# A change to a kernel

A Trainium2 kernel in raw Bass. Each change is traced through the code before it is run; then its result is given, and at the end why.

## The inputs

From the reference program:

~~~python
D_MODEL = 1024
BATCH = 1
SEQ = 256
DEPTH = 2
D_INNER = 2 * D_MODEL
SSM_WIDTH = D_INNER // 2
RET_WIDTH = D_INNER - SSM_WIDTH
SSM_HEAD_DIM = 64
SSM_HEADS = SSM_WIDTH // SSM_HEAD_DIM
SSM_GROUPS = 2
SSM_STATE = 128
CONV_K = 4
CONV_DIM = SSM_WIDTH + 2 * SSM_GROUPS * SSM_STATE
SSM_CHUNK = 128
RET_HEADS = 4
RET_V_DIM = RET_WIDTH // RET_HEADS
RET_QK_DIM = RET_V_DIM // 2
RET_CHUNK = 128
ROPE_BASE = 10000.0
D_FF = 2816
IN_PROJ_DIM = SSM_WIDTH + CONV_DIM + SSM_HEADS + 2 * RET_HEADS * RET_QK_DIM + 2 * RET_WIDTH
NORM_EPS = 1e-6
kernel_name = "hybrid_ssd_retention_macaron_sandwich"
_drawn_inputs = setup_inputs
def setup_inputs(seed: int = 0) -> dict:
    key = jax.random.key(seed)
    ks = iter(jax.random.split(key, 32))
    f32 = jnp.float32
    L = DEPTH
    def normal(shape, scale):
        return jax.random.normal(next(ks), shape, f32) * scale
    def gain(shape):
        return 1.0 + 0.02 * jax.random.normal(next(ks), shape, f32)
    x = jax.random.normal(next(ks), (BATCH, SEQ, D_MODEL), f32)
    positions = jnp.broadcast_to(jnp.arange(SEQ, dtype=jnp.int32)[None], (BATCH, SEQ))
    dt0 = jnp.exp(jax.random.uniform(next(ks), (L, SSM_HEADS), f32, math.log(1e-3), math.log(1e-1)))
    dt_bias = dt0 + jnp.log(-jnp.expm1(-dt0))
    a_log = jnp.log(jax.random.uniform(next(ks), (L, SSM_HEADS), f32, 1.0, 16.0))
    return {
        "x": x,
        "positions": positions,
        "ffn1_pre_norm": gain((L, D_MODEL)),
        "ffn1_w_in": normal((L, D_MODEL, 2 * D_FF), D_MODEL ** -0.5),
        "ffn1_w_out": normal((L, D_FF, D_MODEL), D_FF ** -0.5),
        "ffn1_post_norm": gain((L, D_MODEL)),
        "mix_pre_norm": gain((L, D_MODEL)),
        "mix_w_in": normal((L, D_MODEL, IN_PROJ_DIM), D_MODEL ** -0.5),
        "conv_w": normal((L, CONV_K, CONV_DIM), CONV_K ** -0.5),
        "conv_b": normal((L, CONV_DIM), 0.02),
        "dt_bias": dt_bias,
        "a_log": a_log,
        "d_skip": gain((L, SSM_HEADS)),
        "ssm_norm": gain((L, SSM_WIDTH)),
        "ret_norm": gain((L, RET_WIDTH)),
        "mix_w_out": normal((L, D_INNER, D_MODEL), D_INNER ** -0.5),
        "mix_post_norm": gain((L, D_MODEL)),
        "ffn2_pre_norm": gain((L, D_MODEL)),
        "ffn2_w_in": normal((L, D_MODEL, 2 * D_FF), D_MODEL ** -0.5),
        "ffn2_w_out": normal((L, D_FF, D_MODEL), D_FF ** -0.5),
        "ffn2_post_norm": gain((L, D_MODEL)),
    }
def setup_inputs(seed=0):
    import zlib
    import numpy as np
    out = dict(_drawn_inputs(seed))
    spreads = {}
    factors = {'ffn1_post_norm': 3.091,
     'd_skip': 17.175,
     'ssm_norm': 15.224,
     'ret_norm': 24.391,
     'ffn2_pre_norm': 4.165,
     'ffn2_post_norm': 16.487,
     'conv_b': 3.868,
     'mix_post_norm': 3.1,
     'a_log': 4.164}
    for name, (base, spread) in spreads.items():
        noise = np.random.default_rng([zlib.crc32(name.encode()), seed]).standard_normal(out[name].shape)
        drawn = base * np.exp(spread * noise) if base else spread * noise
        out[name] = __import__('jax').numpy.asarray(drawn.astype(out[name].dtype))
    for name, factor in factors.items():
        out[name] = (out[name] * factor).astype(out[name].dtype)
    return out
~~~

## The kernel

This version passes the check below. Parts that the changes do not touch are left out, as marked.

~~~python
from contextlib import ExitStack
import concourse.bass as bass
from concourse import mybir
F32 = mybir.dt.float32
F32R = mybir.dt.float32r
I32 = mybir.dt.int32
ACT = mybir.ActivationFunctionType
ALU = mybir.AluOpType
P = 128
L = 2
D = 1024
KD = D // P
T = 2
# ... lines 14 to 17 left out
KF = FF // P
XBC = 1536
# ... lines 20 to 25 stand in the diff
MIX_UNITS = 11
MIX_CHUNKS = 2 * MIX_UNITS + 2 * KD // 2
# ... lines 28 to 32 left out
C_ID, C_LE, C_GT, C_DM, C_QD, C_KD, C_IF, C_SUM = 0, 128, 256, 384, 896, 1408, 1412, 1476
N_CONST = C_SUM + HEADS
CUR_PRE = {"f1": 0, "m": 8, "f2": 16}
CUR_SSM, CUR_RET, CUR_CW, CUR_CB, CUR_DTB, CUR_NA, CUR_DS, N_CUR = 24, 32, 40, 88, 100, 116, 132, 148
# ... lines 37 to 53 left out
class Steps:
    def __init__(self, sem, known):
        self.sem, self.known, self.names, self.ahead = sem, known, [], 0
    def ahead_of_loop(self, name, last=False):
        if self.known is None:
            return 1
        to = len(self.known) if last else self.known[name]
        add, self.ahead = to - self.ahead, to
# ... lines 62 to 66 left out
    def at(self, name, l):
        if self.known is None:
            return l * 1 + 1
        if name in EARLY:
            l = l - 1
        return l * len(self.known) + (len(self.known) + self.known[name])
    def last(self, names):
# ... lines 74 to 83 left out
WORK += [("sc0", "dve", "P0"), ("xT2", "act", "xT2"), ("sc1", "dve", "P1"), ("xT3", "act", "xT3")]
WORK += [("cb", "dve", "cb"), ("bT", "act", "bT"), ("dsum", "act", "ed"), ("df00", "act", "E00"),
# ... lines 86 to 100 stand in the diff
    late = ORDER.index("yT0")
    return 4 + i % 4 if i < late else 4 + i % 2
# ... lines 103 to 112 left out
def trunk(nc, a, known):
    with ExitStack() as ctx:
        def sb(name, shape, dt=F32, stack=ctx):
            return stack.enter_context(nc.sbuf_tensor(name, shape, dt))
        def sem(name):
            return ctx.enter_context(nc.semaphore(name))
        ps = ctx.enter_context(nc.psum_tensor("ps", [P, 8, 512], F32))
        raw = sb("raw", [P, RING, CW])
        w_hi = sb("w_hi", [P, RING, CW], F32R)
        w_lo = sb("w_lo", [P, RING, CW], F32R)
# ... lines 123 to 144 left out
        with ExitStack() as ffn_only:
            h_hi = sb("h_hi", [P, KF, T * P], F32R, ffn_only)
            h_lo = sb("h_lo", [P, KF, T * P], F32R, ffn_only)
            gate = sb("gate", [P, 2, UW], F32, ffn_only)
            hh = sb("hh", [P, 2, UW], F32, ffn_only)
# ... lines 150 to 155 stand in the diff
            kT = sb("kT", [P, RH, T * P], F32, under_y)
            bcf = sb("bcf", [P, 4, T * P], F32, under_y)
# ... lines 158 to 160 left out
        y_hi = sb("y_hi", [P, KD, T * P], F32R)
        y_lo = sb("y_lo", [P, KD, T * P], F32R)
        ys = sb("ys", [P, T, D])
        vr = sb("vr", [P, T, D])
        kdt = sb("kdt", [P, RH, P])
        qdT = qT[:, :, P:2 * P]
# ... lines 167 to 178 stand in the diff
        gv = sb("gv", [P, T, RH])
        grs = sb("grs", [P, T, RH])
        bcf_flat = bc[:, :, :, :].rearrange("p i l h -> p (i l h)")
        ident = const[:, C_ID:C_ID + P]
# ... lines 183 to 193 stand in the diff
        post_w_in = sem("post_w_in")
# ... lines 195 to 203 left out
        setup_pool = sem("setup_pool")
# ... lines 205 to 208 left out
        S = {}
        for e in ("pe", "act", "dve", "pool"):
# ... lines 211 to 216 stand in the diff
            return l * LAYER_CHUNKS + BASE[s] + c + 1 + ahead
        def slot_of(s, c):
            return (BASE[s] + c) % RING
        def wait_steps(eng, l, needs):
            for st in S.values():
                names = [n for s_, n in needs if s_ is st]
                if names:
# ... lines 224 to 230 stand in the diff
            def chunk(s, l, c, halves, i=None):
                slot = slot_of(s, c)
                wait_apart(lo_done, chunk_value(s, l, c) + by(i, 4))
                for h, (dst, src) in enumerate(halves):
                    sp.dma_start(dst, src).then_inc(raw_landed[slot], 16)
# ... lines 236 to 240 left out
            def gate_up(s, l, w, c, i=None):
                u, kh = c // 2, c % 2
                dst = raw[:, slot_of(s, c), :].rearrange("p (k g n) -> p k g n", k=4, g=2)
                halves = []
# ... lines 245 to 248 left out
            def down(s, l, w, first, j, i=None):
                c = first + j
                dst = raw[:, slot_of(s, c), :].rearrange("p (k n) -> p k n", k=2)
                halves = []
# ... lines 253 to 269 left out
            def mixer(l):
                for c in range(2 * MIX_UNITS):
                    u, kh = c // 2, c % 2
                    dst = raw[:, slot_of("m", c), :].rearrange("p (k n) -> p k n", k=4)
                    halves = []
# ... lines 275 to 279 left out
                wait_apart(PE.sem, PE.at("ss1", l))
# ... lines 281 to 287 left out
            for t in range(T):
                sp.wait_ge(DV.sem, DV.at(f"f2 res{t}", L - 1))
                sp.dma_start(a["out"][0, t * P:(t + 1) * P, :], x[:, t, :]).then_inc(stored, 16)
            sp.wait_ge(stored, 32)
# ... lines 292 to 297 stand in the diff
                               a[n].rearrange("l (k p) -> (l k) p", p=P)).then_inc(norm_rows_in, 16)
# ... lines 299 to 306 left out
            for l in range(L):
                pool.dma_start(dtw_raw[:, l * KD * HEADS:(l + 1) * KD * HEADS].rearrange("p (k h) -> p k h", k=KD),
                               a["mix_w_in"][l, :, DT0:DT0 + HEADS].rearrange("(k p) h -> p k h", p=P)).then_inc(param_in, 16)
            pool.wait_ge(setup_pool, 1)
            def wait_apart(sem_, value):
                pool.wait_ge(sem_, value)
                pool.sem_inc(pool_waited, 1)
            def inv_root(l, name, j, src, waits, scale, eps, n=1, srct=None, mst=None, out=None, ahead=False):
# ... lines 315 to 329 left out
            def op(l, name, ins):
                ins.then_inc(PO.sem, PO.tick(name))
                return name
# ... lines 333 to 377 left out
            def rotate(l, q, t, par_):
                wait_apart(DV.sem, DV.at(f"rot {q}{t}", l))
# ... lines 380 to 382 left out
                if t == 1:
                    wait_apart(PE.sem, PE.at(f"{q}T0", l))
# ... lines 385 to 388 left out
            def bcast_heads(tile, t, n0=0, n=HEADS):
                return tile[:, t * HEADS + n0:t * HEADS + n0 + n].unsqueeze(2).broadcast_to([P, n, HP])
            def x_heads(tile):
                return tile.rearrange("p (h d) -> p h d", d=HP)
# ... lines 393 to 402 stand in the diff
                phases(l)
# ... lines 404 to 417 left out
                wait_apart(AC.sem, AC.at("xT3", l))
# ... lines 419 to 421 left out
                wait_apart(PE.sem, PE.at("sc1", l))
                op(l, "qdT", pool.tensor_tensor(
                    qdT, qdT, const[:, C_QD:C_QD + RH * P].rearrange("p (h d) -> p h d", h=RH), ALU.mult))
                wait_apart(AC.sem, AC.at("ed", l))
                mine(l, "xdt0")
                op(l, "xde", pool.tensor_tensor(x_heads(xde[:, :]), x_heads(xdt[:, 0, :]), bcast_heads(ed, 0), ALU.mult))
# ... lines 428 to 435 stand in the diff
                decays(l, 1, 3, 7)
                for t in range(T):
                    inv_root(l, f"gn{t}", 0, None, [(DV, f"mv{t}")], 1.0, 1e-5, RH,
# ... lines 439 to 449 left out
        def _(act):
            act.wait_ge(setup_pool, 1)
# ... lines 452 to 457 stand in the diff
                            + 32 * ((BASE[s] + c) // RING + 1))
                act.wait_ge(weights_used, chunk_value(s, l, c) + by(i, 4))
                act.activation(w_hi[:, slot, :], raw[:, slot, :], ACT.Copy).then_inc(hi_done, 1)
            def wait(st, name, l):
                act.wait_ge(st.sem, st.at(name, l))
            def postsq(l, s, t):
                b = 2 + 4 * t
                wait(PE, f"{s} acc{t}", l)
                act.activation(tmp2[:, t, :], ps[:, b:b + 2, :].rearrange("p a n -> p (a n)"), ACT.Square,
# ... lines 467 to 481 stand in the diff
                        col = CUR_PRE[s] + kk
                        ins = act.activation(u_hi[:, kk, t * P:(t + 1) * P], ps[:, 4 + 2 * t + b, k * P:(k + 1) * P],
                                             ACT.Copy, scale=cur[:, col:col + 1])
                    name = f"{s} uhi{t}{b}"
                    ins.then_inc(AC.sem, AC.ahead_of_loop(name) if ahead else AC.tick(name))
            def silu(s, l, m, i=None):
# ... lines 488 to 490 left out
                if m in (0, 2):
                    wait(PO, f"{s} pre{t}", l)
# ... lines 493 to 541 left out
            def mixer(l):
                def cell(m, s="m"):
                    act.wait_ge(PE.sem, PE.at(f"cell{m}", l))
                def done(name, ins):
                    ins.then_inc(AC.sem, AC.tick(name))
                def item(name):
                    wait(PE, name, l)
                    return ps[:, work_bank(name), :]
# ... lines 550 to 629 left out
                wait(PE, "dsum", l)
# ... lines 631 to 641 left out
                decay_exp(1, 0)
                for g in range(GROUPS):
# ... lines 644 to 654 stand in the diff
                sp_(18)
                gate_silu("z", 2)
# ... lines 657 to 677 left out
                    sp_(n)
# ... lines 679 to 686 stand in the diff
            presq(0, "f1", 0, ahead=True)
            with act.Fori(0, L) as l:
                enter_rest(l, "f1")
                ffn("f1", l)
                wait(PO, "phases", l)
# ... lines 692 to 701 left out
        def _(dve):
            dve.sem_inc(lo_done, RING)
# ... lines 704 to 706 left out
            def split(s, l, c, i=None):
                slot = slot_of(s, c)
                dve.wait_ge(hi_done, chunk_value(s, l, c) + by(i, 4))
                dve.tensor_tensor(w_lo[:, slot, :], raw[:, slot, :], w_hi[:, slot, :].bitcast(F32),
                                  ALU.subtract).then_inc(lo_done, 1)
            def wait(st, name, l):
                dve.wait_ge(st.sem, st.at(name, l))
            def done(name, ins):
                ins.then_inc(DV.sem, DV.tick(name))
            def chain(name, l, ins):
                ins.then_inc(DV.sem, DV.tick(name))
                dve.wait_ge(DV.sem, DV.at(name, l))
            def residual(l, s, n, t):
                b = 2 + 4 * t
                wait(PO, f"{s} post{t}", l)
                dve.wait_ge(post_w_in, l * 48 + 16 * (n + 1))
                chain(f"{s} scaled{t}", l, dve.scalar_tensor_tensor(
                    tmp2[:, t, :], ps[:, b:b + 2, :].rearrange("p a n -> p (a n)"), rstd[:, t:t + 1], post_w[:, :],
                    ALU.mult, ALU.mult))
# ... lines 726 to 733 stand in the diff
                        col = CUR_PRE[s] + kk
                        ins = dve.scalar_tensor_tensor(
                            u_lo[:, kk, t * P:(t + 1) * P], ps[:, 4 + 2 * t + b, k * P:(k + 1) * P],
                            cur[:, col:col + 1], u_hi[:, kk, t * P:(t + 1) * P].bitcast(F32), ALU.mult, ALU.subtract)
                    if ahead:
                        ins.then_inc(DV.sem, DV.ahead_of_loop(f"{s} ulo{t}{b}", last=b == 1))
                    else:
                        done(f"{s} ulo{t}{b}", ins)
            def product(s, l, m, i=None):
# ... lines 743 to 745 left out
                if m in (0, 2):
                    wait(PO, f"{s} pre{t}", l)
                dve.scalar_tensor_tensor(hh[:, m % 2, :], ps[:, m % 4, UW:2 * UW], rstd[:, 2 + t:3 + t],
                                         gate[:, m % 2, :], ALU.mult, ALU.mult).then_inc(h_ready, 1)
# ... lines 750 to 793 left out
            def mixer(l):
                def item(name):
                    wait(PE, name, l)
                    return ps[:, work_bank(name), :]
# ... lines 798 to 814 left out
                def softplus():
                    b = item("dtT")
                    for t in range(T):
                        o = slice(t * HEADS, (t + 1) * HEADS)
                        ins = dve.scalar_tensor_tensor(dtr[:, o], b[:, o], rstd[:, 2 + t:3 + t],
# ... lines 820 to 822 left out
                def softplus2():
                    wait(AC, "ex", l)
                    chain("dmx", l, dve.tensor_scalar(dmx, dtr, 0.0, None, ALU.max))
                    chain("sp0", l, dve.tensor_scalar(z1, ex, 2.0, None, ALU.add))
                    chain("sp1", l, dve.reciprocal(z1, z1))
                    chain("sp2", l, dve.tensor_tensor(z1, z1, ex, ALU.mult))
                    chain("sp3", l, dve.tensor_tensor(z2, z1, z1, ALU.mult))
                    chain("sp4", l, dve.tensor_scalar(zq, z2, 1.0 / 15, None, ALU.mult))
                    for n in (13, 11, 9, 7, 5, 3):
                        chain(f"zq{n}", l, dve.scalar_tensor_tensor(zq, zq, 1.0 / n, z2, ALU.add, ALU.mult))
                    chain("sp5", l, dve.scalar_tensor_tensor(zq, zq, 1.0, z1, ALU.add, ALU.mult))
                    chain("dt", l, dve.scalar_tensor_tensor(dt, zq, 2.0, dmx, ALU.mult, ALU.add))
# ... lines 835 to 840 stand in the diff
                    chain(f"xr {m}", l, dve.tensor_tensor(
                        src.rearrange("p (f n) -> p f n", f=2), ps[:, m % 4, :].rearrange("p (f n) -> p f n", f=2),
                        rrow[:, :].unsqueeze(1).broadcast_to([P, 2, T * P]), ALU.mult))
                    for tap in range(3, -1, -1):
                        for f in range(2):
# ... lines 846 to 852 left out
                            else:
                                ins = dve.scalar_tensor_tensor(o[:, sh:256], s_[:, 0:256 - sh], w, o[:, sh:256],
# ... lines 855 to 901 left out
                def gated(a_, i):
                    t, half = i % 2, i // 2
# ... lines 904 to 908 left out
                def ssm_norm(t):
                    wait(PO, f"ssm rs{t}", l)
                    done(f"yn{t}", dve.tensor_scalar(ys[:, t, :], ys[:, t, :], rstd[:, 4 + t:5 + t], None, ALU.mult))
                def yT(a_, j):
                    wait(AC, f"{a_}T{j}", l)
                    b = ps[:, work_bank(f"{a_}T{j}"), :]
                    for kk in range(2):
                        k = 2 * j + kk
                        hi, lo, col = (y_hi, y_lo, CUR_SSM) if a_ == "y" else (u_hi, u_lo, CUR_RET)
                        ins = dve.scalar_tensor_tensor(lo[:, k, :], b[:, kk * 256:(kk + 1) * 256],
                                                       cur[:, col + k:col + k + 1], hi[:, k, :].bitcast(F32),
                                                       ALU.mult, ALU.subtract)
                    done(f"{a_}T{j}", ins)
                def sp_(n):
                    if 4 <= n + 2 < MIX_CHUNKS:
# ... lines 924 to 929 stand in the diff
                rotate("q", 0, 0, None)
# ... lines 931 to 937 left out
                sp_(4)
# ... lines 939 to 945 stand in the diff
                scores(0)
                conv(7, [(PE, "xT1")])
                sp_(8)
# ... lines 949 to 954 stand in the diff
                done("cb", dve.tensor_tensor(
                    mcb[:, :, :, :].rearrange("p c g n -> p (c g) n"), item("cb").rearrange("p (a n) -> p a n", a=4),
                    le.unsqueeze(1).broadcast_to([P, 4, P]), ALU.mult))
                wait(DV, "cb", l)
# ... lines 959 to 1008 left out
                yT("r", 3)
# ... lines 1010 to 1017 stand in the diff
                wait(DV, "f1 ulo11", l)
                wait(PE, "param T", l)
                done("cur next", dve.tensor_copy(cur[:, 0:8], ps[:, 5, bass.ds(l * 8 + 8, 8)]))
# ... lines 1021 to 1034 left out
                end_layer(l)
        @block.tensor
# ... lines 1037 to 1042 stand in the diff
                pe.wait_ge(st.sem, st.at(name, l))
            def three(out, s_hi, s_lo, m_hi, m_lo, start, stop, release=False):
# ... lines 1045 to 1049 left out
            def norm_transpose(l, s, t, ahead=False):
                pe.wait_ge(x_in[t], 16)
                if not ahead:
# ... lines 1053 to 1058 stand in the diff
                    name = f"{s} normT{t}{b}" if b == 0 else f"{s} normT{t}"
                    ins.then_inc(PE.sem, PE.ahead_of_loop(name, last=b == 1) if ahead else PE.tick(name))
            def after_unit(n):
                return n == 0 or n == 3 or (n >= 4 and n % 2 == 0)
            def cell(s, l, n, i=None):
                u, t = cell_place(n)
                c0, bank, last = 2 * u, n % 4, t == 1
# ... lines 1066 to 1071 stand in the diff
                    for k in range(4):
                        kk = 4 * kh + k
                        cols = slice(k * 512, (k + 1) * 512)
# ... lines 1075 to 1080 left out
            def down(s, l, first, j, tts, stat, last, nj):
                c = first + j
                slot = slot_of(s, c)
                pe.wait_ge(lo_done, chunk_value(s, l, c, RING))
                for k in range(2):
                    kt = 2 * j + k
                    hi, lo, kk = stat(kt)
# ... lines 1088 to 1104 left out
                    ins.then_inc(PE.sem, PE.tick(f"{s} acc{t}"))
            def ffn(s, l, then):
# ... lines 1107 to 1114 stand in the diff
                    pe.wait_ge(h_ready, ffn_value(s, l, m, 4) + by(i, 4))
# ... lines 1116 to 1121 left out
                if s == "f1":
                    pe.wait_ge(norm_rows_in, 16 * 7)
                    wait(DV, "f1 ulo01", l)
                    pe.transpose(ps[:, 5, 0:104], rows[:, :], ident[0:104, 0:104])
                    pe.transpose(ps[:, 5, 104:200], rows_w[:, :], ident[0:96, 0:96]).then_inc(PE.sem, PE.tick("param T"))
# ... lines 1127 to 1150 left out
            def mixer(l):
                def work(name):
                    before = work_before(name)
                    need = [(S[before[1]], before[2])] if before else []
                    b = ps[:, work_bank(name), :]
                    kind, last = name[:2], None
                    if name == "rr":
                        wait_steps(pe, l, need + [(PO, "m pre1")])
                        for t in range(T):
                            last = pe.matmul(b[:, t * P:(t + 1) * P], rstd[:, 2 + t:3 + t].broadcast_to([P, P]), ident,
                                             start=True, stop=True)
                    elif name == "dt":
                        wait_steps(pe, l, need + [(DV, "dtw lo")])
                        for k in range(KD):
                            for u_ in (u_hi, u_lo):
                                last = pe.matmul(b[0:2 * HEADS, 0:T * P], dtw[:, k, :], u_[:, k, :],
                                                 start=k == 0 and u_ is u_hi, stop=k == KD - 1 and u_ is u_lo)
                    elif name == "dtT":
                        wait_steps(pe, l, need + [(AC, "dtf")])
                        for t in range(T):
                            last = pe.matmul(b[:, t * HEADS:(t + 1) * HEADS], dtf[:, t, :],
                                             const[0:2 * HEADS, C_SUM:C_SUM + HEADS], start=True, stop=True)
                    elif kind in ("qT", "kT"):
                        t = int(name[2])
                        wait_steps(pe, l, need + [(PO, f"rot {name[0]}{t}")])
                        for h in range(RH):
                            last = pe.transpose(b[:, h * P:(h + 1) * P],
                                                tmp[:, 2 + "qk".index(name[0]), h * P:(h + 1) * P], ident)
                    elif kind == "xT":
                        m = 4 + int(name[2])
                        wait_steps(pe, l, need + [(AC, f"silu {m}")])
                        for t in range(T):
                            for f in range(2):
                                last = pe.transpose(b[:, (2 * t + f) * P:(2 * t + f + 1) * P],
                                                    tmp[:, m % 2, f * 256 + t * P:f * 256 + (t + 1) * P], ident)
                    elif kind == "sc":
# ... lines 1187 to 1189 left out
                        for h in range(RH):
                            last = pe.matmul(b[:, h * P:(h + 1) * P], kT[:, h, cs], qT[:, h, cs], start=True, stop=True)
                    elif name == "cb":
                        wait_steps(pe, l, need + [(AC, "silu 9")])
                        for c in range(T):
                            cs = slice(c * P, (c + 1) * P)
                            for g in range(GROUPS):
                                o = (c * GROUPS + g) * P
                                last = pe.matmul(b[:, o:o + P], bcf[:, g, cs], bcf[:, GROUPS + g, cs], start=True, stop=True)
                    elif name == "bT":
                        wait_steps(pe, l, need + [(AC, "silu 8")])
                        for g in range(GROUPS):
                            last = pe.transpose(b[:, g * P:(g + 1) * P], bcf[:, g, 0:P], ident)
                    elif name == "dsum":
                        wait_steps(pe, l, need + [(DV, "da")])
                        pe.matmul(b[:, 0:HEADS], gt, da[:, 0:HEADS], start=True, stop=True)
# ... lines 1206 to 1214 stand in the diff
                            qq = 2 * g + q
                            own = [(DV, f"M{c}{qq}")]
                            wait_steps(pe, l, own if q else need + own + [(PO, f"xdt{c}")])
                            for h in range(4):
                                o = (4 * q + h) * HP
                                hd = g * 512 + o
                                last = pe.matmul(b[:, o:o + HP], em[:, qq % 2, h, :], xdt[:, c, hd:hd + HP],
                                                 start=True, stop=True)
                            if q == 0:
                                last.then_inc(PE.sem, PE.tick(name + "h"))
                    elif kind == "ss":
                        g = int(name[2])
                        wait_steps(pe, l, need + [(AC, "bT"), (PO, "xde")])
                        last = pe.matmul(b, btok[:, g, :], xde[:, g * 512:(g + 1) * 512], start=True, stop=True)
                    elif kind == "yx":
                        g = int(name[2])
                        wait_steps(pe, l, need + [(AC, f"ss{g}")])
                        last = pe.matmul(b, bcf[:, GROUPS + g, P:2 * P], state[:, g, :], start=True, stop=True)
                    elif kind == "rs":
                        i = int(name[2])
                        wait_steps(pe, l, need + [(PO, "kdt"), (AC, f"v{2 * i}")])
                        for h in range(2):
                            hd = 2 * i + h
                            last = pe.matmul(b[:, h * RV:(h + 1) * RV], kdt[:, hd, :], vr[:, 0, hd * RV:(hd + 1) * RV],
                                             start=True, stop=True)
                    elif kind in ("r0", "r1"):
                        c, half = int(name[1]), int(name[2])
# ... lines 1242 to 1245 left out
                        for h in range(2):
                            hd = 2 * half + h
                            o = b[:, h * RV:(h + 1) * RV]
                            last = pe.matmul(o, pr[:, c, hd, :], vr[:, c, hd * RV:(hd + 1) * RV], start=True, stop=c == 0)
                            if c == 1:
                                last = pe.matmul(o, qdT[:, hd, :], rstate[:, hd, :], start=False, stop=True)
                    elif kind in ("yT", "rT"):
                        j = int(name[2])
                        src = ys if kind == "yT" else vr
                        wait_steps(pe, l, need + [(DV, f"yn{t}" if kind == "yT" else f"g{2 * (j // 2) + t}")
                                                  for t in range(T)])
                        for kk in range(2):
                            for t in range(T):
                                k = 2 * j + kk
                                o = (2 * kk + t) * P
                                last = pe.transpose(b[:, o:o + P], src[:, t, k * P:(k + 1) * P], ident)
# ... lines 1262 to 1269 stand in the diff
                    u, t = cell_place(m)
                    if kind in "xb":
                        half = m % 2
                        pe.wait_ge(lo_done, chunk_value("m", l, 2 * u + 1, RING))
# ... lines 1274 to 1292 left out
                for j in range(4):
                    wait(DV, f"yT{j}", l)
# ... lines 1295 to 1297 left out
                            work(f"rT{2 * j + i}")
# ... lines 1299 to 1304 stand in the diff
                ffn("f2", l, "f1")
# ... lines 1306 to 1309 left out
def constants(np):
# ... lines 1311 to 1321 left out
    c[0:2 * HEADS, C_SUM:C_SUM + HEADS] = np.tile(np.eye(HEADS), (2, 1))
# ... lines 1323 to 1341 left out
~~~

## The check

Each version is built for the chip and then run in the instruction-level simulator with its race detector on. The run must end, and the outputs must be finite and agree with the reference within bounds. A version can fail by a data race, a semaphore race, a deadlock, NaN or inf, wrong values, a read of memory that it has not written, or a refusal by the build. The simulator fills memory that was never written with NaN and refuses most reads of bytes that still belong to an earlier tile.

## Change 1, to the kernel above

~~~diff
--- before.py
+++ after.py
@@ -20,6 +20,7 @@
 HEADS, HP, GROUPS = 16, 64, 2
 RH, RK, RV = 4, 128, 256
 EPS = 1e-6
+WARM = (8, 16)
 RING = 4
 CW = 4 * 512
 FFN_CHUNKS = 2 * UNITS + KF // 2
@@ -86,15 +87,15 @@
          ("df01", "act", "E01"), ("df02", "act", "E02"),
          ("df03", "act", "E03"), ("yi00", "dve", "y00"), ("df10", "act", "E10"), ("yi01", "dve", "y01"),
          ("ss0", "act", "ss0"), ("ss1", "act", "ss1"), ("df11", "act", "E11"),
-         ("rs0", "act", "rs0"), ("rs1", "act", "rs1"), ("df12", "act", "E12"), ("yi10", "dve", "y10"),
-         ("yx0", "dve", "yx0"), ("df13", "act", "E13"), ("r00", "dve", "rn00"), ("r01", "dve", "rn01"),
+         ("df12", "act", "E12"), ("yi10", "dve", "y10"), ("yx0", "dve", "yx0"), ("df13", "act", "E13"),
+         ("rs0", "act", "rs0"), ("rs1", "act", "rs1"), ("r00", "dve", "rn00"), ("r01", "dve", "rn01"),
          ("yi11", "dve", "y11"), ("yx1", "dve", "yx1"), ("r10", "dve", "rn10"), ("r11", "dve", "rn11")]
 WORK += [(f"yT{j}", "dve", f"yT{j}") for j in range(4)] + [(f"rT{j}", "dve", f"rT{j}") for j in range(4)]
 ORDER = [w[0] for w in WORK]
 AFTER = {"rr": 3, "dt": 3, "qT0": 3, "kT0": 3, "dtT": 3, "qT1": 4, "kT1": 5, "xT0": 5, "xT1": 6, "sc0": 7, "xT2": 7, "sc1": 8,
-         "xT3": 8, "cb": 10, "bT": 10, "dsum": 10, "df00": 10, "df01": 11, "df02": 11, "df03": 12,
-         "yi00": 12, "df10": 12, "yi01": 13, "ss0": 13, "ss1": 13, "df11": 13, "rs0": 14, "rs1": 14,
-         "df12": 14, "yi10": 15, "yx0": 15, "df13": 15, "r00": 15, "r01": 16, "yi11": 16, "yx1": 16,
+         "xT3": 8, "cb": 11, "bT": 11, "dsum": 11, "df00": 12, "df01": 12, "df02": 13, "df03": 13,
+         "yi00": 13, "df10": 14, "yi01": 14, "ss0": 14, "ss1": 14, "df11": 14, "rs0": 15, "rs1": 15,
+         "df12": 15, "yi10": 15, "yx0": 15, "df13": 15, "r00": 16, "r01": 16, "yi11": 16, "yx1": 16,
          "r10": 17, "r11": 17, "yT0": 19, "yT1": 19, "yT2": 20, "yT3": 20}
 def work_bank(name):
     i = ORDER.index(name)
@@ -150,6 +151,7 @@
             turn = sb("turn", [P, 7, T * 64], F32, ffn_only)
             tmpp = sb("tmpp", [P, 10, T * 64], F32, ffn_only)
             first_rows = sb("first_rows", [L * KD, P], F32, ffn_only)
+            zeros = sb("zeros", [P, 512], mybir.dt.bfloat16, ffn_only)
             unused = sb("unused", [P, 1], F32, ffn_only)
         with ExitStack() as under_y:
             qT = sb("qT", [P, RH, T * P], F32, under_y)
@@ -167,12 +169,17 @@
         xdt = sb("xdt", [P, T, D])
         xde = post_w
         state = sb("state", [P, GROUPS, 512])
+        with ExitStack() as under_rstate:
+            uda1 = sb("uda1", [P, 2, 4, P], F32R, under_rstate)
         rstate = sb("rstate", [P, RH, RV])
-        uda = sb("uda", [P, 2, 4, P])
-        dtf = uda[0:2 * HEADS, 0, 0:T, :]
+        uda0 = sb("uda0", [P, 2, 4, P], F32R)
+        gt_r = sb("gt_r", [P, P], F32R)
         em = sb("em", [P, 2, 4, P])
+        dtf = em[0:2 * HEADS, 0, 0:T, :]
         pr = sb("pr", [P, T, RH, P])
         dts = sb("dts", [P, 10, T * HEADS])
+        da_hi = sb("da_hi", [P, T * HEADS], F32R)
+        da_lo = sb("da_lo", [P, T * HEADS], F32R)
         dtr, nab, ex, z1, z2, zq, dt, da, ed, dmx = (dts[:, i, :] for i in range(10))
         bn = sb("bn", [P, T, RH, 6])
         mv = sb("mv", [P, T, RH, 2])
@@ -183,11 +190,13 @@
         le = const[:, C_LE:C_LE + P]
         gt = const[:, C_GT:C_GT + P]
         x_in = [sem(f"x_in{t}") for t in range(T)]
+        x_in_half = sem("x_in_half")
         ident_in = sem("ident_in")
         norm_rows_in = sem("norm_rows_in")
         const_in = sem("const_in")
         param_in = sem("param_in")
         raw_landed = [sem(f"raw_landed{i}") for i in range(RING)]
+        half_hi = sem("half_hi")
         hi_done = sem("hi_done")
         lo_done = sem("lo_done")
         weights_used = sem("weights_used")
@@ -211,6 +220,8 @@
             S[e] = Steps(sem(f"{e}_steps"), known and known[e])
         PE, AC, DV, PO = S["pe"], S["act"], S["dve"], S["pool"]
         block = ctx.enter_context(nc.Block())
+        def uda(i, part):
+            return (uda0, uda1)[i % 2][:, part, :, :]
         def ffn_value(f, l, n, ahead=0):
             return l * (2 * CELLS) + (f == "f2") * CELLS + n + 1 + ahead
         def chunk_value(s, l, c, ahead=0):
@@ -224,7 +235,7 @@
                     eng.wait_ge(st.sem, st.at(st.last(names), l))
         @block.sync
         def _(sp):
-            sp.dma_start(x[:, 0, :], a["x"][0, 0:P, :]).then_inc(x_in[0], 16)
+            sp.dma_start(x[:, 0, 0:D // 2], a["x"][0, 0:P, 0:D // 2]).then_inc(x_in[0], 16)
             def wait_apart(sem_, value):
                 sp.wait_ge(sem_, value)
                 sp.sem_inc(sp_waited, 1)
@@ -292,6 +303,7 @@
         @block.gpsimd
         def _(pool):
             pool.memset(neg_half[:, :], -0.5).then_inc(setup_pool, 1)
+            pool.memset(zeros[:, :], 0.0).then_inc(setup_pool, 1)
             names = ["ffn1_pre_norm", "mix_pre_norm", "ffn2_pre_norm", "ssm_norm", "ret_norm"]
             for i, n in enumerate(names):
                 pool.dma_start(rows[16 * i:16 * i + 16, :],
@@ -393,10 +405,11 @@
             def decays(l, c, q, i):
                 if i >= 2:
                     wait_apart(PE.sem, PE.at(f"df{(i - 2) // 4}{(i - 2) % 4}", l))
-                wait_apart(DV.sem, DV.at("da", l))
-                d = da[:, c * HEADS + 4 * q:c * HEADS + 4 * q + 4].unsqueeze(2).broadcast_to([P, 4, P])
-                op(l, f"uda{c}{q}", pool.tensor_tensor(
-                    uda[:, i % 2, :, :], le.unsqueeze(1).broadcast_to([P, 4, P]), d, ALU.mult))
+                wait_apart(DV.sem, DV.at("da lo", l))
+                for part, tile in enumerate((da_hi, da_lo)):
+                    d = tile[:, c * HEADS + 4 * q:c * HEADS + 4 * q + 4].bitcast(F32).unsqueeze(2).broadcast_to([P, 4, P])
+                    op(l, f"uda{c}{q}" + " lo" * part, pool.tensor_tensor(
+                        uda(i, part), le.unsqueeze(1).broadcast_to([P, 4, P]), d, ALU.mult))
             inv_root(0, "f1 pre0", 2, None, [(AC, "f1 presq0")], 1.0 / D, EPS, ahead=True)
             with pool.Fori(0, L) as l:
                 pre(l, "f1", 1)
@@ -428,8 +441,8 @@
                 skip = cur[:, CUR_DS:CUR_DS + HEADS].unsqueeze(2).broadcast_to([P, HEADS, HP])
                 op(l, "skip0", pool.tensor_tensor(x_heads(ys[:, 0, :]), x_heads(ys[:, 0, :]), skip, ALU.mult))
                 decays(l, 1, 0, 4)
+                decays(l, 1, 1, 5)
                 op(l, "xdt1", pool.tensor_tensor(x_heads(xdt[:, 1, :]), x_heads(ys[:, 1, :]), bcast_heads(dt, 1), ALU.mult))
-                decays(l, 1, 1, 5)
                 mine(l, "xdt1")
                 op(l, "skip1", pool.tensor_tensor(x_heads(ys[:, 1, :]), x_heads(ys[:, 1, :]), skip, ALU.mult))
                 decays(l, 1, 2, 6)
@@ -452,6 +465,7 @@
             act.activation(unused[:, :], neg_half[:, 0:1], ACT.Silu).then_inc(setup_act, 1)
             act.dma_start(const[:, 0:P], a["const"][:, 0:P]).then_inc(ident_in, 16)
             act.dma_start(first_rows[:, :], a["ffn1_pre_norm"].rearrange("l (k p) -> (l k) p", p=P)).then_inc(ident_in, 16)
+            act.dma_start(x[:, 0, D // 2:], a["x"][0, 0:P, D // 2:]).then_inc(x_in_half, 16)
             def split(s, l, c, i=None):
                 slot = slot_of(s, c)
                 act.wait_ge(raw_landed[slot], l * (32 * LAYER_CHUNKS // RING) + by(i, 32)
@@ -467,15 +481,17 @@
                                accum_out=ssq[:, t:t + 1]).then_inc(AC.sem, AC.tick(f"{s} postsq{t}"))
             def presq(l, s, t, ahead=False):
                 act.wait_ge(x_in[t], 16)
-                if not ahead:
+                if ahead:
+                    act.wait_ge(x_in_half, 16)
+                else:
                     before, lb = {"f1": ("f2", l - 1), "m": ("f1", l), "f2": ("m", l)}[s]
                     wait(DV, f"{before} res{t}", lb)
                 act.activation(tmp2[:, t, :], x[:, t, :], ACT.Square, accum_out=ssq[:, 2 + t:3 + t]).then_inc(
                     AC.sem, AC.ahead_of_loop("f1 presq0", last=True) if ahead else AC.tick(f"{s} presq{t}"))
-            def norm_hi(l, s, t, ahead=False):
+            def norm_hi(l, s, t, ahead=False, halves=(0, 1)):
                 if (s, t) == ("f1", 0) and not ahead:
                     wait(DV, "cur next", l - 1)
-                for b in range(2):
+                for b in halves:
                     wait(PE, f"{s} normT{t}{b}" if b == 0 else f"{s} normT{t}", l)
                     for k in range(4):
                         kk = 4 * b + k
@@ -644,11 +660,11 @@
                     done(f"ss{g}", act.copy(state[:, g, :], item(f"ss{g}")))
                 sp_(15)
                 decay_exp(1, 1)
-                for i in range(2):
-                    done(f"rs{i}", act.copy(rstate[:, 2 * i:2 * i + 2, :].rearrange("p h n -> p (h n)"), item(f"rs{i}")))
                 decay_exp(1, 2)
                 sp_(16)
                 decay_exp(1, 3)
+                for i in range(2):
+                    done(f"rs{i}", act.copy(rstate[:, 2 * i:2 * i + 2, :].rearrange("p h n -> p (h n)"), item(f"rs{i}")))
                 gate_silu("z", 0)
                 sp_(17)
                 gate_silu("z", 1)
@@ -679,8 +695,12 @@
             act.wait_ge(setup_pe, 1)
             act.copy(cur[:, 0:8], ps[:, 0, 0:8]).then_inc(setup_act, 1)
             act.wait_ge(setup_act, 2)
-            norm_hi(0, "f1", 0, ahead=True)
-            split("f1", 0, 0)
+            norm_hi(0, "f1", 0, ahead=True, halves=[0])
+            act.wait_ge(raw_landed[0], 32)
+            for h in range(2):
+                act.activation(w_hi[:, 0, h * CW // 2:(h + 1) * CW // 2], raw[:, 0, h * CW // 2:(h + 1) * CW // 2],
+                               ACT.Copy).then_inc(hi_done if h else half_hi, 1)
+            norm_hi(0, "f1", 0, ahead=True, halves=[1])
             act.dma_start(x[:, 1, :], a["x"][0, P:2 * P, :]).then_inc(x_in[1], 16)
             split("f1", 0, 1)
             split("f1", 0, 2)
@@ -726,8 +746,8 @@
                 if t == 1:
                     dve.sem_inc(post_w_free, 1)
                 done(f"{s} res{t}", dve.tensor_tensor(x[:, t, :], x[:, t, :], tmp2[:, t, :], ALU.add))
-            def norm_lo(l, s, t, ahead=False):
-                for b in range(2):
+            def norm_lo(l, s, t, ahead=False, halves=(0, 1)):
+                for b in halves:
                     wait(AC, f"{s} uhi{t}{b}", l)
                     for k in range(4):
                         kk = 4 * b + k
@@ -835,6 +855,8 @@
                     chain("da", l, dve.scalar_tensor_tensor(
                         da.rearrange("p (t h) -> p t h", t=T), dt.rearrange("p (t h) -> p t h", t=T), -1.0,
                         na[:, :].unsqueeze(1).broadcast_to([P, T, HEADS]), ALU.mult, ALU.mult))
+                    chain("da hi", l, dve.tensor_copy(da_hi[:, :], da))
+                    done("da lo", dve.tensor_tensor(da_lo[:, :], da, da_hi[:, :].bitcast(F32), ALU.subtract))
                 def conv(m, free):
                     wait_steps(dve, l, [(PE, f"cell{m}")] + free)
                     src = tmp[:, 2 + m % 2, :]
@@ -924,6 +946,7 @@
                         split("m", l, n + 2)
                 dve.wait_ge(param_in, N_PARAM)
                 dt_in = dtw_raw[:, bass.ds(l * (KD * HEADS), KD * HEADS)].rearrange("p (k h) -> p k h", k=KD)
+                done("gt_r", dve.tensor_copy(gt_r[:, :], gt))
                 chain("dtw hi", l, dve.tensor_copy(dtw[:, :, 0:HEADS], dt_in))
                 done("dtw lo", dve.tensor_tensor(dtw[:, :, HEADS:], dt_in, dtw[:, :, 0:HEADS].bitcast(F32), ALU.subtract))
                 sp_(0)
@@ -939,7 +962,6 @@
                 conv(4, [(PO, "rot k1"), (PE, "qT1"), (AC, "rr")])
                 sp_(5)
                 conv(5, [(PE, "kT1")])
-                softplus2()
                 sp_(6)
                 conv(6, [(PE, "xT0")])
                 sp_(7)
@@ -949,6 +971,7 @@
                 conv(8, [(PE, "xT2")])
                 sp_(9)
                 conv(9, [(PE, "xT3")])
+                softplus2()
                 scores(1)
                 sp_(10)
                 sp_(11)
@@ -1010,8 +1033,14 @@
                 for n in range(24, MIX_CHUNKS - 2):
                     sp_(n)
             dve.wait_ge(setup_act, 2)
-            norm_lo(0, "f1", 0, ahead=True)
-            for c in range(3):
+            norm_lo(0, "f1", 0, ahead=True, halves=[0])
+            for h in range(2):
+                half = slice(h * CW // 2, (h + 1) * CW // 2)
+                dve.wait_ge(hi_done if h else half_hi, 1)
+                ins = dve.tensor_tensor(w_lo[:, 0, half], raw[:, 0, half], w_hi[:, 0, half].bitcast(F32), ALU.subtract)
+            ins.then_inc(lo_done, 1)
+            norm_lo(0, "f1", 0, ahead=True, halves=[1])
+            for c in range(1, 3):
                 split("f1", 0, c)
             with dve.Fori(0, L) as l:
                 enter_rest(l, "f1")
@@ -1037,6 +1066,9 @@
         def _(pe):
             pe.sem_inc(weights_used, RING - 1)
             pe.sem_inc(hT_filled, 2)
+            pe.wait_ge(setup_pool, 2)
+            for _i in range(WARM[0]):
+                pe.matmul(ps[:, 7, :], zeros[:, 0:P], zeros[:, :], start=True, stop=True)
             pe.wait_ge(ident_in, 32)
             pe.transpose(ps[:, 0, 0:16], first_rows[:, :], ident[0:16, 0:16]).then_inc(setup_pe, 1)
             def wait(st, name, l):
@@ -1053,6 +1085,8 @@
                     before, lb = {"f1": ("f2", l - 1), "m": ("f1", l), "f2": ("m", l)}[s]
                     wait(DV, f"{before} res{t}", lb)
                 for b in range(2):
+                    if ahead and b:
+                        pe.wait_ge(x_in_half, 16)
                     for k in range(4):
                         kk = 4 * b + k
                         ins = pe.transpose(ps[:, 4 + 2 * t + b, k * P:(k + 1) * P], x[:, t, kk * P:(kk + 1) * P], ident)
@@ -1066,6 +1100,8 @@
                 for kh in range(2):
                     if n == 1 and kh == 1:
                         norm_transpose(l, s, 1)
+                    if n in (0, 2):
+                        wait(DV, f"{s} ulo{t}{kh}", l)
                     c = c0 + kh
                     slot = slot_of(s, c)
                     pe.wait_ge(lo_done, chunk_value(s, l, c, RING) + by(i, 4))
@@ -1107,8 +1143,6 @@
                 def one(n, i=None):
                     u, t = cell_place(n)
                     pe.wait_ge(h_ready, ffn_value(s, l, n - 4, 4) + by(i, 4))
-                    if n in (0, 2):
-                        wait(DV, f"{s} ulo{t}1", l)
                     ins = cell(s, l, n, i)
                     ins.then_inc(cell_filled, 1)
                 def turn_h(m, i=None):
@@ -1206,9 +1240,10 @@
                         last = pe.matmul(b[:, HEADS:2 * HEADS], le, da[:, HEADS:2 * HEADS], start=True, stop=True)
                     elif kind == "df":
                         c, q = int(name[2]), int(name[3])
-                        wait_steps(pe, l, need + [(PO, f"uda{c}{q}")])
-                        last = pe.matmul(b, gt, uda[:, (4 * c + q) % 2, :, :].rearrange("p h n -> p (h n)"),
-                                         start=True, stop=True)
+                        wait_steps(pe, l, need + [(PO, f"uda{c}{q} lo")])
+                        for part in range(2):
+                            last = pe.matmul(b, gt_r[:, :], uda(4 * c + q, part).rearrange("p h n -> p (h n)"),
+                                             start=part == 0, stop=part == 1)
                     elif kind == "yi":
                         c, g = int(name[2]), int(name[3])
                         for q in range(2):
@@ -1262,8 +1297,6 @@
                     last.then_inc(PE.sem, PE.tick(name))
                 for m in range(CELLS):
                     kind, i = MIX_CELL[m]
-                    if m in (0, 2):
-                        wait(DV, f"m ulo{m // 2}1", l)
                     if m >= 4:
                         st, name = MIX_FREE[m - 4]
                         wait(S[st], name, l)
@@ -1299,6 +1332,8 @@
                 wait(DV, "rT3", l)
                 down_tail("m", l, CELLS, 8, stat, "f2")
             norm_transpose(0, "f1", 0, ahead=True)
+            for _i in range(WARM[1]):
+                pe.matmul(ps[:, 7, :], zeros[:, 0:P], zeros[:, :], start=True, stop=True)
             with pe.Fori(0, L) as l:
                 ffn("f1", l, "m")
                 mixer(l)
~~~

### Trace

**Step 1: the hunks in order.**
- `WARM = (8, 16)`: counts for added matmuls.
- `WORK`/`AFTER`: rs0, rs1 move behind df13; cb..df12, rs0, rs1 and r00 shift to later cells. Banks 4..7 follow `work_bank`.
- Buffers: `zeros` (bf16), `uda1` under `rstate`, `uda0`, `gt_r`, `da_hi`, `da_lo`; `dtf` moves from `uda` to `em`.
- Semaphores `x_in_half`, `half_hi`; `uda()` becomes a function.
- SP loads half of x tile 0, ACT the other half.
- Pool: zeros memset; `decays` writes hi and lo; `decays(l, 1, 1, 5)` precedes xdt1.
- ACT: presq wait, `norm_hi` halves, rs copies after `decay_exp(1, 3)`, chunk 0 split in two halves.
- DVE: `norm_lo` halves, da hi/lo, `gt_r`, softplus2 after conv 9, chunk 0 in halves.
- PE: warm matmuls on bank 7, half wait, ulo waits moved into `cell`, df as two F32R matmuls.

**Step 2: x tile 0.** Can something read columns 512..1023 too soon? PE block b=0 reads kk 0..3, columns 0..511, after `x_in[0]` 16. Block b=1 waits `x_in_half` 16. ACT presq reads the whole row and waits for both. The residual's read of x follows acc0, downstream of all these waits. Closed.

**Step 3: setup_pool.** Pool now increments it twice. ACT waits for 1 and needs neg_half; that memset is first in Pool's queue, and the Trainium skill's "PSUM — Partial Sum Buffer" calls that queue strict FIFO, so the first increment belongs to it. PE waits for 2, which covers zeros. Nothing printed expects a total of exactly 1.

**Step 4: chunk 0.** `raw_landed[0]` 32 equals the old formula, 32 * (0 // 4 + 1). The dropped `weights_used` wait was for value 1, with 3 given at PE's start. ACT h=0 increments `half_hi` to 1; h=1 increments `hi_done` to 1. DVE waits for each in turn, then gives one `lo_done`. `split("f1", 0, 1)` waits `hi_done` 2, as before. The first DVE half has no increment, but the second follows it in the strict FIFO queue. ACT order is uhi00, half, half, uhi01; DVE order is ulo00, half, half, ulo01. No wait in either points backward, and the `ahead_of_loop` calls keep their order.

**Step 5: warm matmuls.** Zeros is [P, 512] bf16, stationary 128 columns, moving 512, and the output is fp32, one 2 KiB bank. The next user of bank 7 is normT1, by PE itself. ACT and DVE read banks 4 and 5 meanwhile, and ACT reads bank 0, so no bank is shared. Each uses start and stop.

**Step 6: overlay of the ffn scope.** Bytes from the scope's start, taking UW = 256 (two UW fill the 512 columns): h 45056, gate and hh to 49152, turn to 52736, tmpp to 57856, first_rows to 58368, zeros to 59392. The other side: y_hi, y_lo, ys, vr 32768, kdt 34816, xdt 43008, state 47104, rstate/uda1 51200, uda0 55296, gt_r 55808, em 59904. Thus zeros lies under em and gt_r under tmpp. The first em write is ACT's dtf in the mixer, after PE's dt, so after the warm reads. Does gt_r overwrite live tmpp? If tmpp serves `phases`, as its T*64 shape suggests, Pool finishes it before `f1 post`, which DVE awaits in residual. ACT's use is on left-out lines after `wait(PO, "phases", l)`. In the old layout em covered the same part of tmpp, although gt_r is written earlier than em was. This remains a small risk.

**Step 7: uda1 against rstate.** Each takes 2*4*128*4 = 4096 bytes. Odd i (1, 3, 5, 7) use uda1. The last reader is df13. ACT writes rstate after `item("rs0")`, and PE issues rs0 after df13; matmuls complete in program order. In the next layer Pool writes uda01 after `da lo`, itself downstream of r11 and the whole second FFN. No overlap survives. Slot reuse inside a layer: i waits df of i-2, and PE waits for the `" lo"` tick, which counts both Pool writes.

**Step 8: dtf in em.** Former readers of em are yi11 of the previous layer, ahead of this layer's dt on PE. ACT's next em write waits df00, after dtT read dtf. Ordered both ways.

**Step 9: operands.** Pool writes F32R from F32 and bitcast inputs in SBUF. Multiplying by 0 or 1 keeps hi exact, and lo carries the remainder. PE gets F32R on both sides, 512 columns, start on part 0 and stop on part 1. `chain("da hi")` orders the subtraction. gt_r needs const loaded: whether DVE awaits `const_in` directly is left out, but Pool's phases should need the C_IF columns, and DVE follows Pool through `f1 post`.

**Step 10: moved ulo waits.** Cell 0 kh=0 reads kk 0..3 after ulo00; kh=1 reads kk 4..7 after ulo01. Cell 2 does the same for t=1, and by its end ulo11 is known before banks 4..7 become work banks. Mixer cell 2 writes bank 2, where acc0 lay; DVE's ulo00 comes after res0. `at` with "f1 ulo00" needs that name in EARLY, on a left-out line; without it PE would await this layer's end. It is already produced ahead of the loop through `ahead_of_loop`, so a set of all early names would hold it, but the line is unseen.

**Step 11: deadlock over the new order.** AFTER is monotone along ORDER: df11 14, df12..rs1 15, r00..yx1 16, r10 17. Four places back: df12 awaits y01, yi10 ss0, yx0 ss1, df13 E11, rs0 E12, rs1 y10, r00 yx0, r01 E13, yi11 rs0, yx1 rs1. ACT runs ss0, ss1, E11, E12, E13, rs0, rs1. E12 needs em slot 0, free at yi10h, which needs neither E12 nor rs. The chain advances.
For softplus2: conv 9 needs cell 9 and xT3, not da. dsum after cell 11 needs chunk 11, split by DVE's `sp_(9)` before conv 9. Cell 12 needs chunk 13, from `sp_(11)` ahead of the cb product. Cell 14 before df10 needs chunk 15; DVE's and ACT's places for it are left out. ACT's printed `sp_(15)` follows ss1, so earlier ones should precede `decay_exp(1, 0)`. Pool's earlier decays(1,1) awaits df03, independent of xdt1.

**Step 12: forecast.** No printed line breaks an order. Net growth is 768 bytes. The riskiest new access is uda1 beneath rstate, closed by placing rs0 behind df13 in WORK with `item("rs0")` on ACT. The remaining doubt is a hang through unseen EARLY or split positions. The change should pass.

Verdict before the run: it passes the check (chance of passing: 79 in 100).

### Result

The version passed the check.

## Why change 1 passed

A near version read memory that it had not written, or went out of bounds:

~~~text
RuntimeError: Attempt to read data for sbuf tensor qT (id: 38) accessed memory that's potentially conflicting with
  - y_hi (line 116, 
~~~

From that version to this one (the hunks that bear on the fault; 19 others are left out):

~~~diff
--- before.py
+++ after.py
@@ -87,6 +88,6 @@
          ("df03", "act", "E03"), ("yi00", "dve", "y00"), ("df10", "act", "E10"), ("yi01", "dve", "y01"),
          ("ss0", "act", "ss0"), ("ss1", "act", "ss1"), ("df11", "act", "E11"),
-         ("rs0", "act", "rs0"), ("rs1", "act", "rs1"), ("df12", "act", "E12"), ("yi10", "dve", "y10"),
-         ("yx0", "dve", "yx0"), ("df13", "act", "E13"), ("r00", "dve", "rn00"), ("r01", "dve", "rn01"),
+         ("df12", "act", "E12"), ("yi10", "dve", "y10"), ("yx0", "dve", "yx0"), ("df13", "act", "E13"),
+         ("rs0", "act", "rs0"), ("rs1", "act", "rs1"), ("r00", "dve", "rn00"), ("r01", "dve", "rn01"),
          ("yi11", "dve", "y11"), ("yx1", "dve", "yx1"), ("r10", "dve", "rn10"), ("r11", "dve", "rn11")]
 WORK += [(f"yT{j}", "dve", f"yT{j}") for j in range(4)] + [(f"rT{j}", "dve", f"rT{j}") for j in range(4)]
@@ -168,5 +170,8 @@
         xde = post_w
         state = sb("state", [P, GROUPS, 512])
+        with ExitStack() as under_rstate:
+            uda1 = sb("uda1", [P, 2, 4, P], F32R, under_rstate)
         rstate = sb("rstate", [P, RH, RV])
+        uda0 = sb("uda0", [P, 2, 4, P], F32R)
         gt_r = sb("gt_r", [P, P], F32R)
         em = sb("em", [P, 2, 4, P])
@@ -215,6 +222,5 @@
         block = ctx.enter_context(nc.Block())
         def uda(i, part):
-            k = 4 * (i % 2) + 2 * part
-            return y_hi[:, k:k + 2, :].rearrange("p a (h n) -> p (a h) n", h=2)
+            return (uda0, uda1)[i % 2][:, part, :, :]
         def ffn_value(f, l, n, ahead=0):
             return l * (2 * CELLS) + (f == "f2") * CELLS + n + 1 + ahead
@@ -651,9 +661,9 @@
                 sp_(15)
                 decay_exp(1, 1)
-                for i in range(2):
-                    done(f"rs{i}", act.copy(rstate[:, 2 * i:2 * i + 2, :].rearrange("p h n -> p (h n)"), item(f"rs{i}")))
                 decay_exp(1, 2)
                 sp_(16)
                 decay_exp(1, 3)
+                for i in range(2):
+                    done(f"rs{i}", act.copy(rstate[:, 2 * i:2 * i + 2, :].rearrange("p h n -> p (h n)"), item(f"rs{i}")))
                 gate_silu("z", 0)
                 sp_(17)
~~~

The decay operand needs a home that no live tile shares. The near version built it in `y_hi`: `k = 4 * (i % 2) + 2 * part`, so even items take `y_hi` rows 0 to 3 and odd items rows 4 to 7, 4096 bytes each. `qT` and `kT` come first in `under_y`, 4096 bytes each, so `y_hi` lies on both. Even decays therefore overwrote `qT`, whose second half is still needed as `qdT` by `r10` and `r11`. The message names exactly this pair, `qT` against `y_hi`; which reader stopped is not shown.

Here `return (uda0, uda1)[i % 2][:, part, :, :]` uses `uda0`, which shares no bytes with another mixer tile, and `uda1` under `rstate`. The latter is where this version could most easily break. The new order keeps it right: `WORK` places `rs0` and `rs1` behind `df13`, the last reader of `uda1`, and ACT copies into `rstate` only after `item(f"rs{i}")`. PE matmuls complete in program order, as the Trainium skill's TensorE page states. With the old order, `df13` stood after `rs0`, and the copy could have overwritten its operand (not run).

The rule, from code and message: bytes shared by two tiles need the last read of one before the first write of the other.

On a chip. No chip run of this version is shown, and a pass in the simulator leaves that open.

The trace in hindsight. The forecast was right. Step 7 decided it: `uda1` is 4096 bytes, `df13` reads it last, and `rs0` follows. The offsets of step 6 recount to 59392 and 59904 bytes, the growth to 768, and the four-back list of step 11 is correct.

Resting on left-out lines: step 6 for ACT's use of `tmpp` (and the assumed UW = 256), step 9 for the `const_in` wait, step 10 for `EARLY`, and step 11 for split positions. The pass settles in the simulator that none of these stops the run or corrupts it beyond the check. The trace did not consider the near version's home for the decays, which this code no longer has.

To carry over. When a working tile is moved onto another tile's bytes, list every tile allocated over those bytes and check that the last reader of each is ordered before the first write of the next, including after a reorder of the work list.
